# A change to a kernel

A Trainium2 kernel in Tile. Each change is traced through the code before it is run; then its result is given, and at the end why.

## The reference

~~~python
import numpy as np
def setup_inputs():
    batch, seq, dim = 32, 1024, 2048
    return {
        "grad_output": np.random.randn(batch, seq, dim).astype(np.float32),
    }
def reference(grad_output: np.ndarray) -> np.ndarray:
    return np.sum(grad_output, axis=(0, 1)).astype(np.float32)
import numpy as _np_drawn
_drawn = setup_inputs
def setup_inputs():
    _np_drawn.random.seed(23049383)
    return _drawn()
~~~

## The kernel

This version passes the check below.

~~~python
from contextlib import ExitStack
import concourse.bass as bass
import concourse.tile as tile
from concourse import mybir
from concourse._compat import with_exitstack
P = 128
X = 128
ROWS = 8
RING = 3
FOLDS = (3, 3, 3)
PAIR = 2
SINGLE = (2, 1)
PLACES = (0, 3, 8, 11, 6, 13, 14)
N = 512
PART = (256, 128, 128)
@with_exitstack
def kernel_body(
    ctx: ExitStack,
    tc: tile.TileContext,
    grad_output: bass.AP,
    out: bass.AP,
):
    nc = tc.nc
    fp32 = mybir.dt.float32
    D = out.shape[-1]
    flat = grad_output.rearrange("b s d -> (b s) d")
    R = flat.shape[0]
    G = P // 4
    W = ROWS * D
    tail_rows = sum(FOLDS) + PAIR + sum(SINGLE) + 1
    n_bulk = R // P // ROWS - (1 + tail_rows) // ROWS
    c1 = 2 * N
    ends = [c1]
    for c in PART:
        ends.append(ends[-1] + 2 * c)
    assert R % (P * ROWS) == 0 and tail_rows == 2 * ROWS - 1 and n_bulk % RING == 0
    assert D == ends[-1] and PART[1] == PART[2] == X and PART[0] % X == 0
    add = mybir.AluOpType.add
    def sb(name, cols):
        return nc.alloc_sbuf_tensor(name, [P, cols], fp32).ap()
    def ps(name):
        return nc.alloc_psum_tensor(name, [P, N], fp32).ap()
    ring = sb("ring", RING * W)
    sumrow = sb("sumrow", D)
    ones = sb("ones", P)
    zero = sb("zero", N)
    warm = sb("warm", 8)
    res1 = ring[:, (n_bulk - 1) % RING * W :][:, :N]
    res = ring[:, (n_bulk - 1) % RING * W + N :][:, : D - c1]
    acc1, acc2, acc3, acc4 = ps("acc1"), ps("acc2"), ps("acc3"), ps("acc4")
    sem = nc.alloc_semaphore
    full = [sem(f"full{s}") for s in range(RING)]
    fold_in = [sem(f"fold_in{k}") for k in range(len(FOLDS))]
    pair_in, paired = sem("pair_in"), sem("paired")
    summed, moved = sem("summed"), sem("moved")
    single_in = [sem(f"single_in{k}") for k in range(len(SINGLE))]
    part_in = [sem(f"part_in{k}") for k in range(4)]
    part_done = [sem(f"part_done{k}") for k in range(4)]
    left_res, right_res = sem("left_res"), sem("right_res")
    cons, folded, free, taken = sem("cons"), sem("folded"), sem("free"), sem("taken")
    stored, warm_in, first_in = sem("stored"), sem("warm_in"), sem("first_in")
    def wait(engine, semaphore, value):
        engine.wait_ge(semaphore, value).then_inc(semaphore, -value)
    def slot(s, r0, r1):
        return ring[:, s * W + r0 * D : s * W + r1 * D]
    row = 0
    def load(dst, m, semaphore):
        nonlocal row
        src = flat[row : row + m * P]
        row += m * P
        if m > 1:
            src = src.rearrange("(p m) d -> p (m d)", p=P)
        return nc.sync.dma_start(out=dst, in_=src).then_inc(semaphore, 16)
    tc.no_tile_sem_insts.add(load(sumrow[:], 1, first_in).ins.name)
    for i in range(RING):
        tc.no_tile_sem_insts.add(load(slot(i, 0, ROWS), ROWS, full[i]).ins.name)
    tc.close()
    tc.compile()
    for i in range(RING, n_bulk):
        nc.sync.wait_ge(free, i - RING + 2)
        load(slot(i % RING, 0, ROWS), ROWS, full[i % RING])
    sizes = FOLDS + (PAIR,) + SINGLE
    tail = []
    for k, semaphore in enumerate(fold_in + [pair_in] + single_in):
        s, q = divmod(PLACES[k], ROWS)
        if q == 0:
            nc.sync.wait_ge(free, n_bulk - RING + 2 + s)
        s = (n_bulk + s) % RING
        assert q + sizes[k] <= ROWS
        load(slot(s, q, q + sizes[k]), sizes[k], semaphore)
        tail.append(slot(s, q, q + sizes[k]))
    s, q = divmod(PLACES[-1], ROWS)
    last = slot((n_bulk + s) % RING, q, q + 1)
    for semaphore, c0, c in zip(part_in, [0] + ends, ends):
        nc.sync.dma_start(out=last[:, c0:c], in_=flat[row:, c0:c]).then_inc(semaphore, 16)
    wait(nc.sync, free, 1 + n_bulk)
    nc.vector.memset(ones[:], 1.0).then_inc(warm_in, 1)
    nc.vector.memset(zero[:], 0.0).then_inc(cons, 1)
    def fold(rows, m):
        while m > 2:
            h = m // 2
            nc.vector.tensor_tensor(
                out=rows[:, : h * D], in0=rows[:, : h * D],
                in1=rows[:, (m - h) * D : m * D], op=add,
            )
            nc.vector.drain()
            m -= h
        wait(nc.vector, taken, 1)
        nc.vector.tensor_tensor(
            out=sumrow[:], in0=rows[:, :D], in1=rows[:, D : 2 * D], op=add
        ).then_inc(folded, 1)
    wait(nc.vector, first_in, 16)
    nc.vector.sem_inc(folded, 1)
    with nc.vector.Fori(0, n_bulk // RING):
        for s in range(RING):
            wait(nc.vector, full[s], 16)
            fold(slot(s, 0, ROWS), ROWS)
    for k, rows in enumerate(tail[: len(FOLDS)]):
        wait(nc.vector, fold_in[k], 16)
        fold(rows, FOLDS[k])
    pair = tail[len(FOLDS)]
    wait(nc.vector, pair_in, 16)
    nc.vector.tensor_tensor(
        out=pair[:, :D], in0=pair[:, :D], in1=pair[:, D:], op=add
    ).then_inc(paired, 1)
    wait(nc.vector, taken, 1)
    wait(nc.vector, summed, 1)
    c = PART[0]
    for sums in acc3, acc4:
        nc.vector.tensor_copy(
            out=sums[: 2 * G, :X], in_=acc2[: 2 * G, c : c + X]
        ).then_inc(moved, 1)
        c += X
    wait(nc.tensor, cons, 1)
    for sums, m in (acc1, P), (acc2, 2 * G):
        nc.tensor.matmul(
            sums[:m, :], lhsT=ones[:, :m], rhs=zero[:, :], start=True, stop=False,
            skip_group_check=True,
        )
    def matmul(sums, g, rhs, stop=False):
        return nc.tensor.matmul(
            sums[g * G : (g + 1) * G, :], lhsT=ones[:, :G], rhs=rhs, start=False,
            stop=stop, tile_position=(0, g * G), skip_group_check=True,
        )
    def sum_row(row):
        for h in range(2):
            matmul(acc1, 2 + h, row[:, h * N : (h + 1) * N])
        halves = row[:, c1:].rearrange("p (k h x) -> p h k x", h=2, x=X)
        for h in range(2):
            ins = matmul(acc2, h, halves[:, h, :, :])
        return ins
    def filler(sums):
        nc.tensor.matmul(
            sums[:, :], lhsT=ones[:], rhs=zero[:], start=True, stop=False,
            skip_group_check=True,
        )
    with nc.tensor.Fori(0, 1 + n_bulk):
        wait(nc.tensor, folded, 1)
        nc.tensor.sem_inc(free, 1)
        sum_row(sumrow).then_inc(taken, 1)
    with nc.tensor.Fori(0, len(FOLDS)):
        for sums in acc3, acc4, acc3:
            filler(sums)
        wait(nc.tensor, folded, 1)
        sum_row(sumrow).then_inc(taken, 1)
    wait(nc.tensor, single_in[0], 16)
    for q in range(SINGLE[0]):
        sum_row(tail[-2][:, q * D : (q + 1) * D])
    wait(nc.tensor, paired, 1)
    sum_row(pair[:, :D])
    wait(nc.tensor, single_in[1], 16)
    sum_row(tail[-1]).then_inc(summed, 1)
    wait(nc.tensor, part_in[0], 16)
    for h in range(2):
        ins = matmul(acc1, 2 + h, last[:, h * N : (h + 1) * N], stop=True)
    ins.then_inc(part_done[0], 1)
    wait(nc.tensor, moved, 2)
    halves = last[:, c1:].rearrange("p (k h x) -> p h k x", h=2, x=X)
    k0 = 0
    for k, sums in enumerate((acc2, acc3, acc4)):
        k1 = k0 + PART[k] // X
        wait(nc.tensor, part_in[1 + k], 16)
        for h in range(2):
            ins = matmul(sums[:, : PART[k]], h, halves[:, h, k0:k1, :], stop=True)
        ins.then_inc(part_done[1 + k], 2)
        k0 = k1
    wait(nc.scalar, warm_in, 1)
    nc.scalar.copy(out=warm[:], in_=ones[:, :8])
    wait(nc.scalar, part_done[0], 1)
    nc.scalar.copy(out=res1[2 * G :, :], in_=acc1[2 * G :, :]).then_inc(left_res, 1)
    halves = res[:1, :].rearrange("p (k h x) -> p h k x", h=2, x=X)
    k0 = 0
    for k, sums in enumerate((acc2, acc3, acc4)):
        k1 = k0 + PART[k] // X
        for h, (engine, copy) in enumerate(
            ((nc.vector, nc.vector.tensor_copy), (nc.scalar, nc.scalar.copy))
        ):
            wait(engine, part_done[1 + k], 1)
            copy(
                out=halves[:, h, k0:k1, :],
                in_=sums[h * G : h * G + 1, : PART[k]].rearrange("p (k x) -> p k x", x=X),
            ).then_inc(right_res, 1)
        k0 = k1
    wait(nc.sync, left_res, 1)
    nc.sync.dma_start(
        out=out[:c1].rearrange("(g x) -> g x", x=N), in_=res1[2 * G :: G, :]
    ).then_inc(stored, 16)
    wait(nc.sync, right_res, 6)
    nc.sync.dma_start(
        out=out[c1:].rearrange("(g x) -> g x", g=1), in_=res[:1, :]
    ).then_inc(stored, 16)
    wait(nc.sync, stored, 32)
_INS = ['grad_output']
_OUTS = [((2048,), 'float32')]
def kernel(**inputs):
    import numpy as _np
    import concourse.bacc as _bacc
    import concourse.tile as _tile
    from concourse import mybir as _mybir
    from concourse.bass_utils import run_bass_kernel_spmd as _run
    nc = _bacc.Bacc("TRN2", target_bir_lowering=False, num_devices=1)
    arrays, args = {}, []
    for name in _INS:
        a = _np.ascontiguousarray(inputs[name])
        if a.dtype.kind in "iu":
            a = a.astype(_np.int64)
        arrays[f"in_{name}_dram"] = a
        args.append(nc.dram_tensor(f"in_{name}_dram", a.shape, _mybir.dt.from_np(a.dtype), kind="ExternalInput").ap())
    for i, (shape, dtype) in enumerate(_OUTS):
        dt = _mybir.dt.from_np(_np.dtype(dtype))
        args.append(nc.dram_tensor(f"out_{i}_dram", shape, dt, kind="ExternalOutput").ap())
    with _tile.TileContext(nc) as tc:
        kernel_body(tc, *args)
    r = _run(nc, [arrays], core_ids=[0])
    got = tuple(r.results[0][f"out_{i}_dram"] for i in range(len(_OUTS)))
    return got[0]
~~~

## The check

Each version is built for the chip and then run in the instruction-level simulator with its race detector on. The run must end, and the outputs must be finite and agree with the reference within bounds. A version can fail by a data race, a semaphore race, a deadlock, NaN or inf, wrong values, a read of memory that it has not written, or a refusal by the build. The simulator fills memory that was never written with NaN and refuses most reads of bytes that still belong to an earlier tile. Tile gives a tile its slot at its first write; tiles of one tag take their slots in the order in which the code first writes them, while other ready work may be reordered; a deadlock over slots is found when the kernel is built.

## Change 1, to the kernel above

~~~diff
--- before.py
+++ after.py
@@ -38,8 +38,8 @@
     add = mybir.AluOpType.add
     def sb(name, cols):
         return nc.alloc_sbuf_tensor(name, [P, cols], fp32).ap()
-    def ps(name):
-        return nc.alloc_psum_tensor(name, [P, N], fp32).ap()
+    def ps(name, banks=1):
+        return nc.alloc_psum_tensor(name, [P, banks * N], fp32).ap()
     ring = sb("ring", RING * W)
     sumrow = sb("sumrow", D)
     ones = sb("ones", P)
@@ -47,7 +47,8 @@
     warm = sb("warm", 8)
     res1 = ring[:, (n_bulk - 1) % RING * W :][:, :N]
     res = ring[:, (n_bulk - 1) % RING * W + N :][:, : D - c1]
-    acc1, acc2, acc3, acc4 = ps("acc1"), ps("acc2"), ps("acc3"), ps("acc4")
+    acc1, acc2, two = ps("acc1"), ps("acc2"), ps("two", 2)
+    acc3, acc4 = two[:, :N], two[:, N:]
     sem = nc.alloc_semaphore
     full = [sem(f"full{s}") for s in range(RING)]
     fold_in = [sem(f"fold_in{k}") for k in range(len(FOLDS))]
@@ -124,13 +125,6 @@
         out=pair[:, :D], in0=pair[:, :D], in1=pair[:, D:], op=add
     ).then_inc(paired, 1)
     wait(nc.vector, taken, 1)
-    wait(nc.vector, summed, 1)
-    c = PART[0]
-    for sums in acc3, acc4:
-        nc.vector.tensor_copy(
-            out=sums[: 2 * G, :X], in_=acc2[: 2 * G, c : c + X]
-        ).then_inc(moved, 1)
-        c += X
     wait(nc.tensor, cons, 1)
     for sums, m in (acc1, P), (acc2, 2 * G):
         nc.tensor.matmul(
@@ -174,7 +168,7 @@
     for h in range(2):
         ins = matmul(acc1, 2 + h, last[:, h * N : (h + 1) * N], stop=True)
     ins.then_inc(part_done[0], 1)
-    wait(nc.tensor, moved, 2)
+    wait(nc.tensor, moved, 1)
     halves = last[:, c1:].rearrange("p (k h x) -> p h k x", h=2, x=X)
     k0 = 0
     for k, sums in enumerate((acc2, acc3, acc4)):
@@ -186,6 +180,11 @@
         k0 = k1
     wait(nc.scalar, warm_in, 1)
     nc.scalar.copy(out=warm[:], in_=ones[:, :8])
+    wait(nc.scalar, summed, 1)
+    nc.scalar.copy(
+        out=two.rearrange("p (k x) -> p k x", k=2)[: 2 * G, :, :X],
+        in_=acc2[: 2 * G, PART[0] :].rearrange("p (k x) -> p k x", k=2),
+    ).then_inc(moved, 1)
     wait(nc.scalar, part_done[0], 1)
     nc.scalar.copy(out=res1[2 * G :, :], in_=acc1[2 * G :, :]).then_inc(left_res, 1)
     halves = res[:1, :].rearrange("p (k h x) -> p h k x", h=2, x=X)
~~~

### Trace

1. Hunks in order.
 - `ps(name, banks=1)`: the PSUM allocation becomes `[P, banks * N]` fp32.
 - `two = ps("two", 2)`, with `acc3, acc4 = two[:, :N], two[:, N:]`: two one-bank tensors become one of 4 KiB per partition.
 - Vector loses `wait(nc.vector, summed, 1)` and two `tensor_copy` instructions, each with `moved` +1.
 - PE: `wait(nc.tensor, moved, 2)` becomes `moved, 1`.
 - ScalarE, after the warm copy: wait on `summed`, then one copy from `acc2` columns 256 on into `two`, with `moved` +1.

2. Constants. D = 2048, N = 512, c1 = 1024, `ends` = 1024, 1536, 1792, 2048. R = 32768. `tail_rows` = 9 + 2 + 3 + 1 = 15, so n_bulk = 32 - 2 = 30, which is divisible by 3. G = 32 and W = 16384. The change touches none of these.

3. PSUM layout. `acc1` and `acc2` take 2 KiB per partition each, and `two` takes 4 KiB: 8 KiB of 16 KiB, the same total as before. Does `acc3` start on a bank boundary? With `acc1` at byte 0 and `acc2` at 2048, `two` starts at 4096. `acc3` is then bank 2 and `acc4`, 512 fp32 further, is bank 3. Every filler writes `sums[:, :]`, 512 columns, which is one whole bank, and the later matmuls write columns 0..255 or 0..127. No matmul crosses a bank.

4. Shapes of the new copy. `two.rearrange("p (k x) -> p k x", k=2)` gives [128, 2, 512]; `[: 2 * G, :, :X]` gives [64, 2, 128], namely columns 0..127 of bank 2 and of bank 3 on partitions 0..63. The source `acc2[:64, 256:]` is 256 columns, split into [64, 2, 128]. The shapes agree. Block k=0 is `acc2` columns 256..383 and goes to `acc3`; block k=1 is 384..511 and goes to `acc4`. The removed loop used c = 256, then 384, so the mapping is the same.

5. Is one ScalarE write across two banks legal? The partitions come from dim 0, with a step of one tensor row, and the later step is 512 fp32 = 2 KiB along the same partition. The Trainium skill's PSUM and SBUF pages let ScalarE read and write PSUM with 4-byte dtypes. They also report ScalarE PSUM reads and writes with a later step of one 2 KiB row landing in the next bank of the same partition. Here that next bank is the second half of the same tensor, so nothing outside it is touched. Both operands are fp32 and element aligned. ScalarE Copy of fp32 moves the partial sums without a narrower dtype in between.

6. Who writes the source first? `acc2` is started by the zero matmul over `acc2[:64, :]`, then accumulated by every `sum_row`. The last is `sum_row(tail[-1]).then_inc(summed, 1)`. `sum_row` returns the h = 1 matmul into `acc2`, the final one in program order. The Trainium skill's TensorE page says that matmuls complete in program order, so `summed` = 1 covers all earlier `acc2` writes. ScalarE holds `wait(nc.scalar, summed, 1)` immediately before the copy. The source is complete.

7. Do the accumulate bits survive in `acc3` and `acc4`? The trips of `Fori(0, len(FOLDS))` run fillers on `acc3`, `acc4`, `acc3` with `start=True`. After the third trip each bank holds zeros on 128 partitions and 512 columns, with the bits set. No `start=True` matmul follows in either bank. ScalarE writes neither set nor clear bits. The final `matmul(sums[:, : PART[k]], h, ...)` has `start=False`, so on columns 0..127 and quadrants 0 and 1 it adds to the copied values. Could the filler on `acc4` clear bank 2 now that the two share a tensor? The zero region is the 2 KiB bank containing the output, so it does not.

8. Could a filler overwrite the copied data or collide with it? The fillers precede the `summed` matmul on PE, and the copy follows it. That closes the write-after-write order.

9. What does PE do during the copy? After `summed` it waits for `part_in[0]` and writes `acc1` partitions 64..127, bank 0. ScalarE reads bank 1 and writes banks 2 and 3. There is no shared bank. PE's next `acc2`, `acc3` or `acc4` write comes after `wait(nc.tensor, moved, 1)`, and `moved` is attached to the copy itself. Both the `acc2` overwrite hazard and the seed of `acc3`/`acc4` are thereby ordered.

10. Semaphore counts. `moved`: one increment, one wait of 1, then -1. `summed`: one increment, and its sole wait moved from Vector to ScalarE. No removed Vector copy leaves a second `moved` increment behind. `taken`: 31 from the bulk loop and 3 from the folds, 34 in total. Vector consumes 30 + 3 inside `fold` and 1 in the retained `wait(nc.vector, taken, 1)`, which makes 34.

11. Deadlock order. ScalarE's queue: `warm_in`, warm copy, `summed`, copy, `part_done[0]`, `left_res` copy, then `part_done[1..3]`. PE's queue: `summed` increment, `part_in[0]`, `part_done[0]`, `moved`, then the remaining parts. PE needs nothing from ScalarE before it raises `summed`. ScalarE needs `part_done[0]` only after raising `moved`, and PE raises `part_done[0]` without needing `moved`. No cycle closes.

12. What did Vector's removed wait also protect? After `taken`, Vector's next instruction is `wait(engine, part_done[1 + k], 1)` with k = 0, then a copy into `res`. `part_done[1]` is raised by an `acc2` matmul that lies after `summed` and `moved` on PE, so the lost order is implied. `res` lies in ring slot 29 % 3 = 2. The tail places use s = 0 and 1, hence slots 0 and 1, so no late load lands there, and Vector's own fold of slot 2 is already confirmed by `taken`.

13. Does sharing a tensor make the final readout conflict? For k = 1 Vector reads `acc3` partition 0 and ScalarE partition 32: different quadrants. PE may meanwhile write `acc4`, which is bank 3. The byte ranges and banks are disjoint exactly as addresses; only the name `two` is shared. ScalarE's own seed write and its later read of `acc3` are separated through `moved` and `part_done[2]`.

14. Python names: `c` is not read after the removed block, while `halves` and `k0` are reassigned before use. `two` is defined before `acc3` and `acc4` are taken from it.

15. Weighing: no fault survives. The riskiest new access is the single ScalarE write over banks 2 and 3. It closes before on `wait(nc.scalar, summed, 1)`, after on `wait(nc.tensor, moved, 1)`, and in addressing on the measured 2 KiB step. The remaining doubt is a builder rule against a two-bank PSUM operand, which the printed lines do not show. The forecast is a pass.

Verdict before the run: it passes the check (chance of passing: 88 in 100).

### Result

The version passed the check. It also gave the right result on a Trainium2 chip.

## Why change 1 passed

A near version failed with a data race:

~~~text
PsumBankConflict: PSUM bank conflict (core 0): DVE READ(acc2) and the earlier Activation READ(acc2) both use PSUM bank 1, partitions 0-31, and nothing orders them: the earlier instruction is Activation instruction #2 and engine DVE is only synchronized with Activation instructions through #0.
Prior Instruction I-272 : ACT TensorCopy out=[dt.float32@acc4_set:[[512, 64], [1, 128]]] in=[dt.float32@acc2_set+384:[[512, 64], [1, 128]]]  update:S[moved]++1
Current Instruction I-205 : DVE TensorCopy out=[dt.float32@acc3_set:[[512, 64], [1, 128]]] in=[dt.float32@acc2_set+256:[[512, 64], [1, 128]]]  update:S[moved]++1
~~~

From that version to this one:

~~~diff
--- before.py
+++ after.py
@@ -39,6 +39,6 @@
     def sb(name, cols):
         return nc.alloc_sbuf_tensor(name, [P, cols], fp32).ap()
-    def ps(name):
-        return nc.alloc_psum_tensor(name, [P, N], fp32).ap()
+    def ps(name, banks=1):
+        return nc.alloc_psum_tensor(name, [P, banks * N], fp32).ap()
     ring = sb("ring", RING * W)
     sumrow = sb("sumrow", D)
@@ -48,5 +48,6 @@
     res1 = ring[:, (n_bulk - 1) % RING * W :][:, :N]
     res = ring[:, (n_bulk - 1) % RING * W + N :][:, : D - c1]
-    acc1, acc2, acc3, acc4 = ps("acc1"), ps("acc2"), ps("acc3"), ps("acc4")
+    acc1, acc2, two = ps("acc1"), ps("acc2"), ps("two", 2)
+    acc3, acc4 = two[:, :N], two[:, N:]
     sem = nc.alloc_semaphore
     full = [sem(f"full{s}") for s in range(RING)]
@@ -125,9 +126,4 @@
     ).then_inc(paired, 1)
     wait(nc.vector, taken, 1)
-    wait(nc.vector, summed, 1)
-    c = PART[0]
-    nc.vector.tensor_copy(
-        out=acc3[: 2 * G, :X], in_=acc2[: 2 * G, c : c + X]
-    ).then_inc(moved, 1)
     wait(nc.tensor, cons, 1)
     for sums, m in (acc1, P), (acc2, 2 * G):
@@ -168,10 +164,10 @@
     sum_row(pair[:, :D])
     wait(nc.tensor, single_in[1], 16)
-    sum_row(tail[-1]).then_inc(summed, 2)
+    sum_row(tail[-1]).then_inc(summed, 1)
     wait(nc.tensor, part_in[0], 16)
     for h in range(2):
         ins = matmul(acc1, 2 + h, last[:, h * N : (h + 1) * N], stop=True)
     ins.then_inc(part_done[0], 1)
-    wait(nc.tensor, moved, 2)
+    wait(nc.tensor, moved, 1)
     halves = last[:, c1:].rearrange("p (k h x) -> p h k x", h=2, x=X)
     k0 = 0
@@ -186,7 +182,7 @@
     nc.scalar.copy(out=warm[:], in_=ones[:, :8])
     wait(nc.scalar, summed, 1)
-    c += X
     nc.scalar.copy(
-        out=acc4[: 2 * G, :X], in_=acc2[: 2 * G, c : c + X]
+        out=two.rearrange("p (k x) -> p k x", k=2)[: 2 * G, :, :X],
+        in_=acc2[: 2 * G, PART[0] :].rearrange("p (k x) -> p k x", k=2),
     ).then_inc(moved, 1)
     wait(nc.scalar, part_done[0], 1)
~~~

The easiest place to break is `acc2`, bank 1, while its partial sums are moved out. In the near version `.then_inc(summed, 2)` released two waits of 1. VectorE then copied `acc2[: 2 * G, c : c + X]` from column 256 and ScalarE from column 384. The columns differ, but bank 1 and partitions 0-31 are shared, and neither engine waits on the other. The message names exactly that pair, I-205 on DVE and I-272 on Activation, both READ(acc2).

The deciding rule is in the message and also in the Trainium skill's PSUM page: two engines may not access one bank and quadrant unordered, reads against reads included.

This version lets one instruction do both moves. `acc3` and `acc4` are halves of `two`, the VectorE copy is gone, `summed` rises by 1, and a single `nc.scalar.copy` reads `acc2[: 2 * G, PART[0] :]`. VectorE first reads `acc2` after `wait(engine, part_done[1 + k], 1)`, and PE raises that only after `wait(nc.tensor, moved, 1)`. The kernel before the change was safe because VectorE made both copies, in order. In the final readout the engines take partitions 0 and 32, different quadrants.

The trace in hindsight. The forecast was right. Step 12 decided it: `part_done[1]` lies after `summed` and `moved` on PE, so VectorE cannot read bank 1 during the ScalarE copy. Steps 6 and 9 order the copy against PE.

Step 3 is false in "the later matmuls write columns 0..255 or 0..127": the `sum_row` matmuls and the `part_in[0]` matmuls into `acc1` write 512 columns. Each still fills one bank, so nothing follows from it. Step 3's byte positions for `acc1`, `acc2` and `two` are assumed, since the allocator is not printed.

The doubt in step 15 about a two-bank PSUM operand is settled: the build accepted it, and the chip result was right.

To carry over. When PSUM copies are moved between VectorE and ScalarE, check each pair of accesses by bank and 32-partition quadrant, reads included, and find the semaphore that orders them; disjoint columns do not help.
